# A change to a kernel

A Trainium2 kernel in Tile for eight cores. Each change is traced through the code before it is run; then its result is given, and at the end why.

## The inputs

From the reference program:

~~~python
D_MODEL = 1024
BATCH = 1
SEQ = 256
DEPTH = 2
GRID_W = 64
CTX_LEN = 256
N_MIXERS = 2
N_ATTN_LAYERS = (DEPTH + 1) // 2
N_LRU_LAYERS = DEPTH // 2
HEAD_DIM = 64
N_HEADS = 16
N_KV_HEADS = 4
GROUP = N_HEADS // N_KV_HEADS
WINDOW = 128
ATTN_BLOCK = 128
ROPE_THETA = 10000.0
D_RNN = 1280
LRU_BLOCKS = 16
LRU_BLOCK_W = D_RNN // LRU_BLOCKS
CONV_W = 4
CONV_LEFT = 2
LRU_C = 8.0
N_EXPERTS = 64
TOP_K = 8
N_GROUPS = 8
TOPK_GROUPS = 4
D_EXPERT = 256
ROUTED_SCALE = 2.5
MOE_BLOCK = 128
RMS_EPS = 1e-6
kernel_name = 'hybrid_swa_sink_rglru_moe_dit'
~~~

The reference program's inputs, by name, type and shape, before any split over the cores:

~~~text
x: bfloat16 [1, 256, 1024]
c: bfloat16 [1, 1024]
ctx: bfloat16 [1, 256, 1024]
c_ctx: bfloat16 [1024]
ada_w: bfloat16 [2, 1024, 6144]
ada_b: bfloat16 [2, 6144]
norm1_g: bfloat16 [2, 1024]
norm2_g: bfloat16 [2, 1024]
attn_w_qkv: bfloat16 [1, 1024, 1536]
attn_w_o: bfloat16 [1, 1024, 1024]
attn_sink: bfloat16 [1, 16]
lru_w_in: bfloat16 [1, 1024, 2560]
lru_conv_w: bfloat16 [1, 4, 1280]
lru_conv_b: bfloat16 [1, 1280]
lru_wa: bfloat16 [1, 2, 16, 80, 80]
lru_ba: bfloat16 [1, 2, 1280]
lru_wx: bfloat16 [1, 2, 16, 80, 80]
lru_bx: bfloat16 [1, 2, 1280]
lru_lam: bfloat16 [1, 2, 1280]
lru_w_out: bfloat16 [1, 1280, 1024]
moe_router_w: bfloat16 [2, 1024, 64]
moe_router_bias: bfloat16 [2, 64]
moe_w_gate: bfloat16 [2, 64, 1024, 256]
moe_w_up: bfloat16 [2, 64, 1024, 256]
moe_w_down: bfloat16 [2, 64, 256, 1024]
shared_w_gate: bfloat16 [2, 1024, 256]
shared_w_up: bfloat16 [2, 1024, 256]
shared_w_down: bfloat16 [2, 256, 1024]
final_g: bfloat16 [1024]
~~~

## The kernel

This version passes the check below. Parts that the changes do not touch are left out, as marked.

~~~python
import numpy as np
import concourse.bass as bass
from concourse import mybir
BF = mybir.dt.bfloat16
F32 = mybir.dt.float32
I32 = mybir.dt.int32
AF = mybir.ActivationFunctionType
OP = mybir.AluOpType
AX = mybir.AxisListType
ALL = [list(range(8))]
# ... lines 11 to 16 stand in the diff
        "ada_b": (None, CORES),
        "moe_w_gate": (None, CORES, None, None),
        "moe_w_up": (None, CORES, None, None),
        "moe_w_down": (None, CORES, None, None),
        "lru_conv_w": (None, None, CORES),
        "lru_conv_b": (None, CORES),
# ... lines 23 to 29 left out
def _tables():
    inv = np.exp(-np.log(10000.0) * np.arange(16, dtype=np.float32) / 16)
    t = np.arange(256)
    row, col = (t // 64).astype(np.float32), (t % 64).astype(np.float32)
    cs = np.zeros((2, 128, 256), np.float32)
    for p in range(128):
        d = p % 64
        ang = (row if d < 32 else col) * inv[d % 16]
        cs[0, p], cs[1, p] = np.cos(ang), np.sin(ang)
    rot = np.zeros((128, 128), np.float32)
    for m in range(128):
        if m % 32 < 16:
            rot[m + 16, m] = -1.0
        else:
            rot[m - 16, m] = 1.0
    i = np.arange(128)
# ... lines 46 to 52 stand in the diff
    cs_np, cm_np = _tables()
    cs_d = nc.inline_tensor(cs_np, name="ropecs")
    cm_d = nc.inline_tensor(cm_np, name="cmats")
    with (
        tc.sbuf_pool(name="sb", bufs=1) as sb,
        tc.sbuf_pool(name="wt", bufs=1) as wt,
        tc.sbuf_pool(name="work", bufs=1) as wk,
        tc.psum_pool(name="psum", bufs=1) as pp,
# ... lines 61 to 67 stand in the diff
        nc.sync.dma_start(out=rowsA[0:8, :], in_=ins["c"][0, :].rearrange("(c p) -> c p", p=128))
        nc.sync.dma_start(out=rowsA[8:16, :], in_=ins["c_ctx"][:].rearrange("(c p) -> c p", p=128))
        ada = []
        for l in range(2):
            ada.append([])
        def load_ada(l):
            for h in range(2):
                t = wt.tile([128, 4, 768], BF, tag="wgu", bufs=6, name=f"ada{l}{h}")
                nc.sync.dma_start(out=t[:], in_=ins["ada_w"][l].rearrange("(c p) n -> p c n", p=128)[:, 4 * h:4 * h + 4])
                ada[l].append(t)
        load_ada(0)
        for l in range(2):
            nc.scalar.dma_start(out=rowsA[16 + 6 * l:22 + 6 * l, :], in_=ins["ada_b"][l].rearrange("(c p) -> c p", p=128))
            nc.scalar.dma_start(out=rowsA[28 + 8 * l:36 + 8 * l, :], in_=ins["norm1_g"][l].rearrange("(c p) -> c p", p=128))
            nc.scalar.dma_start(out=rowsA[44 + 8 * l:52 + 8 * l, :], in_=ins["norm2_g"][l].rearrange("(c p) -> c p", p=128))
        nc.scalar.dma_start(out=rowsA[60:68, :], in_=ins["final_g"][:].rearrange("(c p) -> c p", p=128))
# ... lines 84 to 107 stand in the diff
        rw = sb.tile([128, 2, 8, 64], BF, name="rw")
        for l in range(2):
            nc.scalar.dma_start(out=rw[:, l], in_=ins["moe_router_w"][l].rearrange("(c p) n -> p c n", p=128))
        rowsB = sb.tile([32, 80], BF, name="rowsB")
        nc.vector.memset(rowsB[:], 0.0)
        nc.scalar.dma_start(out=rowsB[0:8, :], in_=ins["lru_conv_w"][0].rearrange("j (n c) -> (j n) c", c=80))
        nc.scalar.dma_start(out=rowsB[8:10, :], in_=ins["lru_conv_b"][0].rearrange("(n c) -> n c", c=80))
        nc.scalar.dma_start(out=rowsB[10:14, :], in_=ins["lru_ba"][0].rearrange("d (n c) -> (d n) c", c=80))
        nc.scalar.dma_start(out=rowsB[14:18, :], in_=ins["lru_bx"][0].rearrange("d (n c) -> (d n) c", c=80))
        nc.scalar.dma_start(out=rowsB[18:22, :], in_=ins["lru_lam"][0].rearrange("d (n c) -> (d n) c", c=80))
        wgate = sb.tile([80, 2, 2, 2, 80], BF, name="wgate")
        for d in range(2):
            nc.scalar.dma_start(out=wgate[:, 0, d], in_=ins["lru_wa"][0, d].rearrange("n c e -> c n e"))
            nc.scalar.dma_start(out=wgate[:, 1, d], in_=ins["lru_wx"][0, d].rearrange("n c e -> c n e"))
        wo = []
        for h in range(2):
            wo.append(wt.tile([128, 4, 1024], BF, tag="wgu", bufs=6, name=f"wo{h}"))
            nc.sync.dma_start(out=wo[h][:], in_=ins["attn_w_o"][0].rearrange("(c p) n -> p c n", p=128)[:, 4 * h:4 * h + 4])
        sgu, sdn = [], []
        for l in range(2):
            sdn.append(wt.tile([128, 2, 1024], BF, tag="sdn", bufs=1, name=f"sdn{l}"))
        def load_shared(l):
            sgu.append(wt.tile([128, 8, 512], BF, tag="wgu", bufs=6, name=f"sgu{l}"))
# ... lines 131 to 137 stand in the diff
            nc.sync.dma_start(out=t[:, :, 256:512], in_=ins["moe_w_up"][l, e].rearrange("(c p) n -> p c n", p=128))
            wgu[l, e] = t
        def load_dn(l, e):
            t = wt.tile([128, 2, 1024], BF, tag="wdn", bufs=8, name=f"wdn{l}_{e}")
            nc.sync.dma_start(out=t[:], in_=ins["moe_w_down"][l, e].rearrange("(c p) n -> p c n", p=128))
            wdn[l, e] = t
        load_shared(0)
        for e in range(8):
# ... lines 146 to 151 stand in the diff
            nc.sync.dma_start(out=win[:, :, g], in_=ins["lru_w_in"][0].rearrange("(c p) n -> p c n", p=128)[:, :, bass.ds(pid * 160 + 1280 * g, 160)])
        wout = wt.tile([80, 2, 1024], BF, name="wout")
        nc.sync.dma_start(out=wout[:], in_=ins["lru_w_out"][0].rearrange("(n c) d -> c n d", c=80))
        load_shared(1)
        for e in range(8):
# ... lines 157 to 169 stand in the diff
        nc.tensor.transpose(pA[:], rowsA[:], idb)
        colA = sb.tile([128, 68], F32, name="colA")
        nc.vector.tensor_copy(out=colA[:], in_=pA[:, 0:68])
        pB = ps([80, 32], BF)
        nc.tensor.transpose(pB[:], rowsB[:], idb[0:32, 0:32])
# ... lines 175 to 177 left out
        nc.scalar.activation(kk[:], colB[:, 18:22], AF.Exp, scale=-1.0)
        nc.scalar.activation(kk[:], kk[:], AF.Ln, bias=1.0)
        hk = sb.tile([80, 4], F32, name="hk")
        nhk = sb.tile([80, 4], F32, name="nhk")
        nc.vector.tensor_scalar(out=hk[:], in0=kk[:], scalar1=-4.0, scalar2=None, op0=OP.mult)
        nc.vector.tensor_scalar(out=nhk[:], in0=kk[:], scalar1=4.0, scalar2=None, op0=OP.mult)
        hb = sb.tile([80, 8], F32, name="hb")
# ... lines 185 to 195 left out
        def ada_layer(l):
            pm = ps([128, 6, 4])
            for j in range(6):
                for c in range(8):
                    nc.tensor.matmul(pm[:, j, :], ada[l][c // 4][:, c % 4, 128 * j:128 * j + 128], s4[:, c, :], start=(c == 0), stop=(c == 7))
            ml = sb.tile([128, 6, 2], F32, name=f"ml{l}")
            nc.vector.tensor_tensor(out=ml[:], in0=pm[:, :, 0:2], in1=colA[:, 16 + 6 * l:22 + 6 * l].unsqueeze(2).to_broadcast([128, 6, 2]), op=OP.add)
            nc.vector.tensor_tensor(out=ml[:], in0=pm[:, :, 2:4], in1=ml[:], op=OP.add)
            md = sb.tile([128, 8, 12], F32, name=f"mod{l}")
            gather(md, ml[:].rearrange("p a b -> p (a b)"))
            mv = md[:].rearrange("p r (a b) -> p (r a) b", b=2)
            mods.append(mv)
        def gather(dst, src):
            with tc.collective(replica_groups=ALL, shared_outs=[dst[:]], sems=1) as cc:
                (s,) = cc.sems
                inc = cc.remote_dma_broadcast_einops(dst[:], src, remote_sem=s, repeat="R p f -> S p R f")
                cc.wait_inc(s, inc, acquire=[dst[:]])
        def alltoall(dst, src):
            with tc.collective(replica_groups=ALL, shared_outs=[dst[:]], sems=1) as cc:
                (s,) = cc.sems
                inc = cc.remote_dma_broadcast_einops(dst[:], src, remote_sem=s, rearrange="R p S f -> S p R f")
                cc.wait_inc(s, inc, acquire=[dst[:]])
# ... lines 218 to 235 left out
        xn = sb.tile([128, 4, 1024], BF, name="xn", tag="xn")
# ... lines 237 to 244 left out
        hT = sb.tile([128, 8, 512], BF, tag="hT", name="hT")
        for i in range(4):
            pt = ps([128, 8, 128], BF, tag="t", bufs=2)
            v = 0 if i < 2 else 1
            for c in range(8):
                nc.tensor.transpose(pt[:, c, :], xn[:, i, 128 * c:128 * c + 128], idb)
            for c in range(8):
                dst = hT[:, c, 128 * i:128 * i + 128]
                if c % 2 == 0:
                    nc.vector.tensor_scalar(out=dst, in0=pt[:, c, :], scalar1=A1[:, c, v:v + 1], scalar2=mods[0][:, c, v:v + 1], op0=OP.mult, op1=OP.add)
                else:
                    nc.scalar.activation(dst, pt[:, c, :], AF.Identity, scale=A1[:, c, v:v + 1], bias=mods[0][:, c, v:v + 1])
        xr = sb.tile([128, 8, 64], F32, name="xr", tag="xa")
        pt = ps([128, 8, 128], BF, tag="t", bufs=2)
        for c in range(8):
            nc.tensor.transpose(pt[:, c, 0:64], xo[:, 128 * c:128 * c + 128], idb[0:64, 0:64])
        nc.vector.tensor_copy(out=xr[:], in_=pt[:, :, 0:64])
        qk = []
        for nm, w in (("q", wq), ("k", wkk)):
# ... lines 264 to 270 stand in the diff
            t1 = wk.tile([128, 256], F32, name="rp1")
            t2 = wk.tile([128, 256], F32, name="rp2")
            nc.vector.tensor_tensor(out=t1[:], in0=pq[:, 0:256], in1=cs[:, 0, :], op=OP.mult)
            nc.vector.tensor_tensor(out=t2[:], in0=pr[:], in1=cs[:, 1, :], op=OP.mult)
            nc.vector.tensor_tensor(out=raw[:, 0:256], in0=t1[:], in1=t2[:], op=OP.add)
            qk.append(raw)
        qT, kT = qk
        vv = sb.tile([128, 4, 64], BF, name="vv")
        pv = ps([128, 4, 64])
        for i in range(4):
# ... lines 281 to 287 stand in the diff
                isx = u < 2
                k0, nk = (0, 512) if isx else (256, 256)
                S = ps([128, 512], tag="s", bufs=2)
                nc.tensor.matmul(S[:, 0:nk], qT[hs, 128 * u:128 * u + 128], kT[hs, k0:k0 + nk], start=True, stop=not isx)
                if isx:
                    mc = 128 if u == 0 else 0
                    nc.tensor.matmul(S[:, mc:mc + 128], idb, msk[:, 128 * u:128 * u + 128], start=False, stop=True)
                st = wk.tile([128, 4], F32, name="st", bufs=3)
                P = wk.tile([128, 512], BF, name="P", bufs=2)
                nc.vector.reduce_max(out=st[:, 0:1], in_=S[:, 0:nk], axis=AX.X)
                nc.vector.tensor_scalar(out=st[:, 0:1], in0=st[:, 0:1], scalar1=0.125, scalar2=sinkf[:, hh:hh + 1], op0=OP.mult, op1=OP.max)
                nc.vector.tensor_scalar(out=st[:, 1:2], in0=st[:, 0:1], scalar1=-1.0, scalar2=None, op0=OP.mult)
                nc.scalar.activation(P[:, 0:nk], S[:, 0:nk], AF.Exp, scale=0.125, bias=st[:, 1:2], accum_out=st[:, 2:3])
                nc.scalar.activation(st[:, 3:4], st[:, 1:2], AF.Exp, bias=sinkf[:, hh:hh + 1])
# ... lines 302 to 306 left out
                for kc in range(n):
                    nc.tensor.transpose(pt[:, kc, :], P[:, 128 * kc:128 * kc + 128], idb)
                PT = wk.tile([128, 4, 128], BF, name="PT", bufs=2)
                nc.scalar.copy(PT[:, 0:n], pt[:, 0:n])
                po = ps([128, 128])
                for kc in range(n):
                    nc.tensor.matmul(po[hs, :], vv[:, k0 // 128 + kc, :], PT[:, kc, :], start=(kc == 0), stop=(kc == n - 1))
                ub = u % 2
                o0 = 0 if isx else 32
                nc.vector.tensor_copy(out=oT[hs, 4 * ub:4 * ub + 4, o0:o0 + 32], in_=po[hs, :].rearrange("p (a b) -> p a b", b=32))
        oR = sb.tile([128, 8, 64], BF, name="oR")
        alltoall(oR, oT[:])
        py = ps([128, 8, 64])
        for m in range(8):
            for r in range(8):
# ... lines 322 to 335 stand in the diff
                nc.tensor.matmul(pm[:], ones[:], sq[:, c, :], start=(c == 0), stop=(c == 7))
            ms = wk.tile([128, T], F32, name="ms" + str(T))
# ... lines 338 to 344 stand in the diff
            n = T // nv
# ... lines 346 to 361 stand in the diff
            for i, hx in enumerate((hb16, hlo)):
                for c in range(8):
                    nc.tensor.matmul(pl[:], hx[:, c, :], rw[:, l, c, :], start=(i + c == 0), stop=(i == 1 and c == 7))
            sco = wk.tile([T, 64], F32, name=f"sco{l}")
            nc.scalar.activation(sco[:], pl[:], AF.Tanh, scale=0.5)
            nc.vector.tensor_scalar(out=sco[:], in0=sco[:], scalar1=0.5, scalar2=0.5, op0=OP.mult, op1=OP.add)
            se = wk.tile([T, 64], F32, name=f"se{l}")
            nc.vector.tensor_tensor(out=se[:], in0=sco[:], in1=rbias[0:T, l, :], op=OP.add)
            g8 = wk.tile([T, 8, 8], F32, name=f"g8{l}")
            for g in range(8):
                nc.vector.max(out=g8[:, g, :], in_=se[:, 8 * g:8 * g + 8])
# ... lines 373 to 380 stand in the diff
            nc.vector.max(out=t8[:, 0:8], in_=se[:])
# ... lines 382 to 396 stand in the diff
                    nc.tensor.matmul(pg[:, j, :], sgu[l][:, c, 128 * j:128 * j + 128], hb16[:, c, :], start=(c == 0), stop=(c == 7))
            sg = wk.tile([128, 2, T], F32, name=f"sg{l}")
            nc.scalar.activation(sg[:], pg[:, 0:2, :], AF.Silu)
            sact = wk.tile([128, 2, T], BF, name=f"sact{l}")
            nc.vector.tensor_tensor(out=sact[:], in0=sg[:], in1=pg[:, 2:4, :], op=OP.mult)
            pd = ps([128, 8, T])
# ... lines 403 to 443 stand in the diff
            return resid(x_in, fsh[:], l, 5, nv, T, f"xmoe{l}")
        x1 = resid(xr[:], py[:], 0, 2, 2, 64, "x1")
        x2 = moe(0, x1[:], 2, 64)
        ada_layer(1)
# ... lines 448 to 461 stand in the diff
                nc.tensor.matmul(pg[:], win[:, c, 0, 80 * n:80 * n + 80], hv[:, c, :, 0:32], start=(c == 0), stop=(c == 7))
            pu = ps([80, 2, 256], tag="s", bufs=2)
            for sgm in range(2):
                for c in range(8):
                    nc.tensor.matmul(pu[:, sgm, :].rearrange("p (r t) -> p r t", t=32), win[:, c, 1, 80 * n:80 * n + 80], hv[:, c, :, 32 * sgm:32 * sgm + 32], start=(c == 0), stop=(c == 7))
            nc.scalar.activation(uf[:, n], pu[:], AF.Identity, scale=colB[:, 4 + n:5 + n], bias=colB[:, 8 + n:9 + n])
            for j, o in ((0, -2), (1, -1), (3, 1)):
                a, b = max(0, -o), 256 - max(0, o)
                nc.vector.scalar_tensor_tensor(out=uf[:, n, :, a:b], in0=pu[:, :, a + o:b + o], scalar=colB[:, 2 * j + n:2 * j + n + 1],
                                               in1=uf[:, n, :, a:b], op0=OP.mult, op1=OP.add)
            nc.gpsimd.tensor_copy(out=ub[:, n, :], in_=uf[:, n].rearrange("p s t -> p (s t)"))
            pgf = pg[:].rearrange("p r t -> p (r t)")
            g2 = wk.tile([80, 256], F32, name="g2")
            g3 = wk.tile([80, 256], F32, name="g3")
            nc.scalar.activation(g2[:], pgf, AF.Square)
            nc.vector.tensor_scalar(out=g2[:], in0=g2[:], scalar1=0.044715, scalar2=1.0, op0=OP.mult, op1=OP.add)
            nc.vector.tensor_tensor(out=g3[:], in0=g2[:], in1=pgf, op=OP.mult)
# ... lines 479 to 484 stand in the diff
        hhf = sb.tile([80, 4, 512], F32, name="hhf", tag="hT")
        for n in range(2):
            uff = uf[:, n].rearrange("p s t -> p (s t)")
            for d in range(2):
                i4 = 2 * d + n
                pr = ps([80, 512], tag="t", bufs=2)
# ... lines 491 to 512 stand in the diff
                nc.vector.tensor_tensor_scan(out=hh[:, 0:256], data0=aa[:, 0:256], data1=ti[:, 0:256], initial=hh[:, 511:512], op0=OP.mult, op1=OP.add)
# ... lines 514 to 531 stand in the diff
            nc.tensor.matmul(py2[:].rearrange("p m t -> p (m t)"), idb, yrcv[:, r, :], start=(r == 0), stop=(r == 7))
        x3 = resid(x2[:, :, 0:32], py2[:], 1, 2, 1, 32, "x3")
        x4 = moe(1, x3[:], 1, 32)
        fo = rms(x4[:], 32, "fo")
        fb = sb.tile([128, 8, 32], BF, name="fb")
        nc.vector.tensor_tensor(out=fb[:], in0=fo[:], in1=colA[:, 60:68].unsqueeze(2).to_broadcast([128, 8, 32]), op=OP.mult)
        pt = ps([32, 8, 128], BF, tag="t", bufs=2)
        for c in range(8):
            nc.tensor.transpose(pt[:, c, :], fb[:, c, :], idb)
        on = sb.tile([32, 1024], BF, name="on")
        nc.vector.tensor_copy(out=on[:], in_=pt[:].rearrange("p c t -> p (c t)"))
        for h in range(2):
            og = sb.tile([32, 8, 512], BF, name=f"og{h}", tag="X" if h else "xn")
            gather(og, on[:, 512 * h:512 * h + 512])
            nc.sync.dma_start(out=outs[0][0].rearrange("(r p) d -> p r d", p=32)[:, :, 512 * h:512 * h + 512], in_=og[:])
~~~

## The check

Each version is built for the chip and then run in the instruction-level simulator with its race detector on. The run must end, and the outputs must be finite and agree with the reference within bounds. A version can fail by a data race, a semaphore race, a deadlock, NaN or inf, wrong values, a read of memory that it has not written, or a refusal by the build. The simulator fills memory that was never written with NaN and refuses most reads of bytes that still belong to an earlier tile. Tile gives a tile its slot at its first write; tiles of one tag take their slots in the order in which the code first writes them, while other ready work may be reordered; a deadlock over slots is found when the kernel is built.

## Change 1, to the kernel above

~~~diff
--- before.py
+++ after.py
@@ -11,6 +11,8 @@
 CORES = ("core_a", "core_b", "hbm")
 EPS = 1e-6
 BIG = 1.0e30
+CAP = (128, 112)
+EXTRA = (True, False)
 def input_shard_spec():
     return {
         "ada_w": (None, None, CORES),
@@ -46,7 +48,8 @@
     msk = np.zeros((128, 256), np.float32)
     msk[:, 0:128] = np.where(i[None, :] <= i[:, None], 0.0, -BIG)
     msk[:, 128:256] = np.where(i[None, :] >= i[:, None], 0.0, -BIG)
-    return cs, np.concatenate([np.eye(128, dtype=np.float32), rot, msk], axis=1)
+    tri = (i[:, None] <= i[None, :]).astype(np.float32)
+    return cs, np.concatenate([np.eye(128, dtype=np.float32), rot, msk, tri], axis=1)
 def kernel(tc, ins, outs):
     nc = tc.nc
     pid = nc.partition_id()
@@ -61,7 +64,7 @@
     ):
         def ps(shape, dt=F32, tag="m", bufs=3):
             return pp.tile(shape, dt, tag=tag, bufs=bufs, name="ps_" + tag)
-        cmf = sb.tile([128, 512], F32, name="cmf", tag="act4")
+        cmf = sb.tile([128, 640], F32, name="cmf", tag="fx")
         nc.scalar.dma_start(out=cmf[:], in_=cm_d[:, :])
         rowsA = sb.tile([128, 128], BF, name="rowsA")
         nc.vector.memset(rowsA[:], 0.0)
@@ -84,24 +87,22 @@
         X = sb.tile([128, 4, 1024], BF, name="X", tag="X")
         nc.sync.dma_start(out=X[:, 0:2], in_=ins["x"][0].rearrange("(i p) d -> p i d", p=128))
         nc.sync.dma_start(out=X[:, 2:4], in_=ins["ctx"][0].rearrange("(i p) d -> p i d", p=128))
-        xo = sb.tile([64, 1024], BF, name="xo", tag="act3")
+        xo = sb.tile([64, 1024], BF, name="xo", tag="on")
         nc.sync.dma_start(out=xo[0:32, :], in_=ins["x"][0, bass.ds(pid * 32, 32), :])
         nc.sync.dma_start(out=xo[32:64, :], in_=ins["ctx"][0, bass.ds(pid * 32, 32), :])
         wqkv = ins["attn_w_qkv"][0].rearrange("(c p) n -> p c n", p=128)
-        wq = sb.tile([128, 8, 128], BF, name="wq", tag="act0")
-        wkk = sb.tile([128, 8, 128], BF, name="wkk", tag="act1")
-        wv = sb.tile([128, 8, 64], BF, name="wv", tag="act7")
+        wq = sb.tile([128, 8, 128], BF, name="wq", tag="yb9")
+        wkk = sb.tile([128, 8, 128], BF, name="wkk", tag="xb")
+        wv = sb.tile([128, 8, 64], BF, name="wv", tag="PTb")
         kvh = pid // 2
         nc.sync.dma_start(out=wq[:], in_=wqkv[:, :, bass.ds(pid * 128, 128)])
         nc.sync.dma_start(out=wkk[:, :, 0:64], in_=wqkv[:, :, bass.ds(kvh * 64 + 1024, 64)])
         nc.sync.dma_start(out=wkk[:, :, 64:128], in_=wqkv[:, :, bass.ds(kvh * 64 + 1024, 64)])
         nc.sync.dma_start(out=wv[:], in_=wqkv[:, :, bass.ds(kvh * 64 + 1280, 64)])
-        cs = sb.tile([128, 2, 256], F32, name="cs", tag="act2")
+        cs = sb.tile([128, 2, 256], F32, name="cs", tag="gel")
         nc.scalar.dma_start(out=cs[:], in_=cs_d.rearrange("a p t -> p a t"))
         sink = sb.tile([128, 2], BF, name="sink")
         nc.scalar.dma_start(out=sink[:], in_=ins["attn_sink"][0:1, bass.ds(pid * 2, 2)].to_broadcast([128, 2]))
-        sel8 = sb.tile([64, 8], F32, name="sel8")
-        nc.scalar.dma_start(out=sel8[:], in_=cm_d[0:64, bass.ds(pid * 8, 8)])
         rbias = sb.tile([64, 2, 64], BF, name="rbias")
         for l in range(2):
             nc.scalar.dma_start(out=rbias[:, l, :], in_=ins["moe_router_bias"][l:l + 1, :].to_broadcast([64, 64]))
@@ -131,7 +132,9 @@
             nc.sync.dma_start(out=sgu[l][:, :, 0:256], in_=ins["shared_w_gate"][l].rearrange("(c p) n -> p c n", p=128))
             nc.sync.dma_start(out=sgu[l][:, :, 256:512], in_=ins["shared_w_up"][l].rearrange("(c p) n -> p c n", p=128))
             nc.sync.dma_start(out=sdn[l][:], in_=ins["shared_w_down"][l].rearrange("(c p) n -> p c n", p=128))
-        wgu, wdn = {}, {}
+        wgu, wdn, stgs = {}, {}, []
+        def stage(l):
+            stgs.append((wt.tile([128, 8, 512], BF, tag="wgu", bufs=6, name=f"stgu{l}"), wt.tile([128, 2, 1024], BF, tag="wdn", bufs=8, name=f"stdn{l}")))
         def load_gu(l, e):
             t = wt.tile([128, 8, 512], BF, tag="wgu", bufs=6, name=f"wgu{l}_{e}")
             nc.sync.dma_start(out=t[:, :, 0:256], in_=ins["moe_w_gate"][l, e].rearrange("(c p) n -> p c n", p=128))
@@ -146,6 +149,7 @@
             load_gu(0, e)
         for e in range(8):
             load_dn(0, e)
+        stage(0)
         load_ada(1)
         win = wt.tile([128, 8, 2, 160], BF, name="win")
         for g in range(2):
@@ -157,13 +161,16 @@
             load_gu(1, e)
         for e in range(8):
             load_dn(1, e)
-        cm = sb.tile([128, 512], BF, name="cm")
+        stage(1)
+        cm = sb.tile([128, 640], BF, name="cm")
         nc.vector.tensor_copy(out=cm[:], in_=cmf[:])
-        idb, rot, msk = cm[:, 0:128], cm[:, 128:256], cm[:, 256:512]
+        idb, rot, msk, tri = cm[:, 0:128], cm[:, 128:256], cm[:, 256:512], cm[:, 512:640]
         ones = sb.tile([128, 128], BF, name="ones")
         nc.vector.memset(ones[:], 1.0)
-        sel = sb.tile([64, 8, 128], BF, name="sel")
-        nc.vector.tensor_copy(out=sel[:], in_=sel8[:].unsqueeze(2).to_broadcast([64, 8, 128]))
+        iota1 = sb.tile([128, 256], BF, name="iota1")
+        nc.gpsimd.iota(iota1[:], [[1, 256]], base=1, channel_multiplier=0, allow_small_or_imprecise_dtypes=True)
+        iota8 = sb.tile([128, 8], F32, name="iota8")
+        nc.gpsimd.iota(iota8[:], [[1, 8]], base=0, channel_multiplier=0, allow_small_or_imprecise_dtypes=True)
         sinkf = sb.tile([128, 2], F32, name="sinkf")
         nc.vector.tensor_copy(out=sinkf[:], in_=sink[:])
         pA = ps([128, 128], BF)
@@ -264,7 +271,7 @@
             pq = ps([128, 512])
             for c in range(8):
                 nc.tensor.matmul(pq[:], w[:, c, :], hT[:, c, :], start=(c == 0), stop=(c == 7))
-            raw = sb.tile([128, 512], BF, name=nm + "raw", tag="act5" if nm == "q" else "act6")
+            raw = sb.tile([128, 512], BF, name=nm + "raw", tag="Pb" if nm == "q" else "hn")
             nc.scalar.copy(raw[:], pq[:])
             pr = ps([128, 256])
             nc.tensor.matmul(pr[:], rot, raw[:, 0:256], start=True, stop=True)
@@ -281,7 +288,7 @@
             for c in range(8):
                 nc.tensor.matmul(pv[:, i, :], hT[:, c, 128 * i:128 * i + 128], wv[:, c, :], start=(c == 0), stop=(c == 7))
         nc.scalar.copy(vv[:], pv[:])
-        oT = sb.tile([128, 8, 64], BF, name="oT")
+        oT = sb.tile([128, 8, 64], BF, name="oT", tag="oT")
         for hh in range(2):
             hs = slice(64 * hh, 64 * hh + 64)
             for u in range(4):
@@ -322,14 +329,14 @@
                 nc.tensor.matmul(py[:, m, :], wo[r // 4][:, r % 4, 128 * m:128 * m + 128], oR[:, r, :], start=(r == 0), stop=(r == 7))
         def resid(x_in, y, l, gs, nv, T, nm):
             n = T // nv
-            t = wk.tile([128, 8, T], F32, name="rt" + str(T))
+            t = wk.tile([128, 8, T], F32, tag="rt", name="rt" + str(T))
             nc.vector.tensor_tensor(out=t[:].rearrange("p c (v n) -> p c v n", v=nv), in0=y.rearrange("p c (v n) -> p c v n", v=nv),
                                     in1=bc(mods[l][:, 8 * gs:8 * gs + 8, 0:nv], nv, n), op=OP.mult)
-            o = sb.tile([128, 8, T], F32, name=nm, tag="xa" if nm == "xmoe0" else nm)
+            o = sb.tile([128, 8, T], F32, name=nm, tag="xa" if nm[:4] == "xmoe" else "x1")
             nc.vector.tensor_tensor(out=o[:], in0=t[:], in1=x_in, op=OP.add)
             return o
         def rms(x, T, nm):
-            sq = wk.tile([128, 8, T], BF, name="sq" + str(T))
+            sq = wk.tile([128, 8, T], BF, tag="sq", name="sq" + str(T))
             nc.vector.tensor_tensor(out=sq[:], in0=x, in1=x, op=OP.mult)
             pm = ps([128, T])
             for c in range(8):
@@ -338,7 +345,7 @@
             nc.vector.tensor_scalar(out=ms[:], in0=pm[:], scalar1=1.0 / 1024, scalar2=EPS, op0=OP.mult, op1=OP.add)
             r = wk.tile([128, T], F32, name="rr" + str(T))
             rsqrt(r[:], ms[:], [128, T], "rq" + str(T))
-            o = sb.tile([128, 8, T], F32, tag="rms" + str(T), name=nm)
+            o = sb.tile([128, 8, T], F32, tag="rms", name=nm)
             nc.vector.tensor_tensor(out=o[:], in0=x, in1=r[:].unsqueeze(1).to_broadcast([128, 8, T]), op=OP.mult)
             return o
         def modulate(h, A, sh, nv, T):
@@ -346,16 +353,70 @@
             v = h[:].rearrange("p c (v n) -> p c v n", v=nv)
             nc.vector.tensor_tensor(out=v, in0=v, in1=bc(A, nv, n), op=OP.mult)
             nc.vector.tensor_tensor(out=v, in0=v, in1=bc(sh, nv, n), op=OP.add)
+        def swiglu_block(xg, wg, wd, C, wcol, nm, y):
+            p_ = ps([128, 4, C], tag="s", bufs=2)
+            for j in range(4):
+                for c in range(8):
+                    nc.tensor.matmul(p_[:, j, :], wg[:, c, 128 * j:128 * j + 128], xg(c), start=(c == 0), stop=(c == 7))
+            sg_ = wk.tile([128, 2, C], BF, name="sge", bufs=2)
+            nc.scalar.activation(sg_[:], p_[:, 0:2, :], AF.Silu)
+            act = sb.tile([128, 2, C], BF, tag="acte", bufs=6, name="act" + nm)
+            nc.vector.tensor_tensor(out=act[:], in0=sg_[:], in1=p_[:, 2:4, :], op=OP.mult)
+            for h in range(2):
+                q_ = ps([C, 512], tag="t", bufs=2)
+                for j in range(2):
+                    nc.tensor.matmul(q_[:], act[:, j, :], wd[:, j, 512 * h:512 * h + 512], start=(j == 0), stop=(j == 1))
+                if h == 0:
+                    nc.scalar.activation(y[:, 0:512], q_[:], AF.Copy, scale=wcol)
+                else:
+                    nc.vector.tensor_scalar(out=y[:, 512:1024], in0=q_[:], scalar1=wcol, scalar2=None, op0=OP.mult)
+        def one_block(l, e, pos, wcol, iot, hall, NT, C, stg, nm):
+            nc.sync.dma_start(out=stg[0][:, :, 0:256], in_=ins["moe_w_gate"][l, bass.ds(e, 1)].rearrange("o (c p) n -> p (o c) n", p=128))
+            nc.sync.dma_start(out=stg[0][:, :, 256:512], in_=ins["moe_w_up"][l, bass.ds(e, 1)].rearrange("o (c p) n -> p (o c) n", p=128))
+            nc.sync.dma_start(out=stg[1][:], in_=ins["moe_w_down"][l, bass.ds(e, 1)].rearrange("o (c p) n -> p (o c) n", p=128))
+            Pb = sb.tile([128, NT, C], BF, tag="Pb", name="Pb" + nm)
+            for t in range(NT):
+                nc.vector.tensor_scalar(out=Pb[:, t, :], in0=iot, scalar1=pos[:, t:t + 1], scalar2=None, op0=OP.is_equal)
+            xb = sb.tile([128, 8, C], BF, tag="xb", name="xb" + nm)
+            for h in range(2):
+                p_ = ps([128, 4, C])
+                for c in range(4):
+                    for t in range(NT):
+                        nc.tensor.matmul(p_[:, c, :], hall[:, t, 512 * h + 128 * c:512 * h + 128 * c + 128], Pb[:, t, :], start=(t == 0), stop=(t == NT - 1))
+                nc.vector.tensor_copy(out=xb[:, 4 * h:4 * h + 4, :], in_=p_[:])
+            pw_ = ps([C, 1], tag="t", bufs=2)
+            for t in range(NT):
+                nc.tensor.matmul(pw_[:], Pb[:, t, :], wcol[:, t:t + 1], start=(t == 0), stop=(t == NT - 1))
+            wb = wk.tile([C, 1], F32, name="wb" + nm)
+            nc.vector.tensor_copy(out=wb[:], in_=pw_[:])
+            PTb = sb.tile([C, NT, 128], BF, tag="PTb", name="PTb" + nm)
+            pt_ = ps([C, NT, 128], BF)
+            for t in range(NT):
+                nc.tensor.transpose(pt_[:, t, :], Pb[:, t, :], idb)
+            nc.vector.tensor_copy(out=PTb[:], in_=pt_[:])
+            yb_ = sb.tile([C, 1024], BF, tag="yb9", name="yb" + nm)
+            swiglu_block(lambda c: xb[:, c, :], stg[0], stg[1], C, wb[:], nm, yb_)
+            return yb_, PTb
         def moe(l, x_in, nv, T):
             N = 8 * T
+            NT = N // 128
+            C = CAP[l]
             A2 = amul(l, 44 + 8 * l, 4, f"A2_{l}")
             h = rms(x_in, T, f"h2_{l}")
             modulate(h, A2[:, :, 0:nv], mods[l][:, 24:32, 0:nv], nv, T)
-            hb16 = sb.tile([128, 8, T], BF, name=f"h2b{l}")
+            hb16 = sb.tile([128, 8, T], BF, name=f"h2b{l}", tag="h2b0")
             nc.vector.tensor_copy(out=hb16[:], in_=h[:])
-            hall = sb.tile([128, 8, 8 * T], BF, tag="hT", name=f"hall{l}")
-            gather(hall, hb16[:].rearrange("p c t -> p (c t)"))
-            hv = hall[:].rearrange("p r (c t) -> p c r t", t=T)
+            hn = sb.tile([T, 1024], BF, name=f"hn{l}", tag="hn")
+            for i in range(2):
+                pt_ = ps([T, 4, 128], BF, tag="t", bufs=2)
+                for c in range(4):
+                    nc.tensor.transpose(pt_[:, c, :], hb16[:, 4 * i + c, :], idb)
+                (nc.vector.tensor_copy if i else nc.scalar.copy)(out=hn[:, 512 * i:512 * i + 512], in_=pt_[:].rearrange("t c p -> t (c p)"))
+            hall = sb.tile([128, NT, 1024], BF, tag="hT", name=f"hall{l}")
+            with tc.collective(replica_groups=ALL, shared_outs=[hall[:]], sems=1) as cc:
+                (s,) = cc.sems
+                inc = cc.remote_dma_broadcast_einops(hall[:], hn[:], remote_sem=s, repeat="R (t p) f -> S (R p) t f", sizes={"p": 16})
+                cc.wait_inc(s, inc, acquire=[hall[:]])
             pl = ps([T, 64])
             hlo = wk.tile([128, 8, T], BF, name="hlo")
             nc.vector.tensor_tensor(out=hlo[:], in0=h[:], in1=hb16[:], op=OP.subtract)
@@ -373,8 +434,7 @@
             gsc = wk.tile([T, 3, 8], F32, name=f"gsc{l}")
             nc.vector.tensor_tensor(out=gsc[:, 0, :], in0=g8[:, :, 0], in1=g8[:, :, 1], op=OP.add)
             nc.vector.max(out=gsc[:, 1, :], in_=gsc[:, 0, :])
-            nc.vector.tensor_scalar(out=gsc[:, 2, :], in0=gsc[:, 0, :], scalar1=gsc[:, 1, 3:4], scalar2=None, op0=OP.is_ge)
-            nc.vector.tensor_scalar(out=gsc[:, 2, :], in0=gsc[:, 2, :], scalar1=BIG, scalar2=-BIG, op0=OP.mult, op1=OP.add)
+            nc.vector.tensor_scalar(out=gsc[:, 2, :], in0=gsc[:, 0, :], scalar1=gsc[:, 1, 3:4], scalar2=-BIG, op0=OP.is_lt, op1=OP.mult)
             sev = se[:].rearrange("t (g e) -> t g e", e=8)
             nc.vector.tensor_tensor(out=sev, in0=sev, in1=gsc[:, 2, :].unsqueeze(2).to_broadcast([T, 8, 8]), op=OP.add)
             t8 = wk.tile([T, 10], F32, name=f"t8{l}")
@@ -382,15 +442,29 @@
             wsel = wk.tile([T, 64], F32, name=f"wsel{l}")
             nc.vector.scalar_tensor_tensor(out=wsel[:], in0=se[:], scalar=t8[:, 7:8], in1=sco[:], op0=OP.is_ge, op1=OP.mult, accum_out=t8[:, 8:9])
             nc.vector.reciprocal(out=t8[:, 9:10], in_=t8[:, 8:9])
-            wn = wk.tile([T, 64], BF, name=f"wn{l}")
+            wn = sb.tile([T, 64], BF, name=f"wn{l}")
             nc.vector.tensor_scalar(out=wn[:], in0=wsel[:], scalar1=t8[:, 9:10], scalar2=2.5, op0=OP.mult, op1=OP.mult)
-            pw = ps([64, T], BF)
-            nc.tensor.transpose(pw[:], wn[:], idb[0:T, 0:T])
-            wTm = sb.tile([64, T], BF, name=f"wT{l}")
-            nc.vector.tensor_copy(out=wTm[:], in_=pw[:])
-            wall = sb.tile([64, 8, T], BF, name=f"wall{l}")
-            gather(wall, wTm[:])
-            wallf = wall[:].rearrange("p r t -> p (r t)")
+            wr = sb.tile([128, NT, 8], BF, name=f"wr{l}")
+            with tc.collective(replica_groups=ALL, shared_outs=[wr[:]], sems=1) as cc:
+                (s,) = cc.sems
+                inc = cc.remote_dma_broadcast_einops(wr[:], wn[:], remote_sem=s, rearrange="R (t p) (S e) -> S (R p) t e", sizes={"p": 16, "e": 8})
+                cc.wait_inc(s, inc, acquire=[wr[:]])
+            M = wk.tile([128, NT, 8], BF, name=f"M{l}")
+            nc.vector.tensor_scalar(out=M[:], in0=wr[:], scalar1=0.0, scalar2=None, op0=OP.is_gt)
+            pq = ps([128, NT + 1, 8])
+            for t in range(NT):
+                for u in range(t):
+                    nc.tensor.matmul(pq[:, t, :], ones[:], M[:, u, :], start=(u == 0), stop=False)
+                nc.tensor.matmul(pq[:, t, :], tri, M[:, t, :], start=(t == 0), stop=True)
+            for t in range(NT):
+                nc.tensor.matmul(pq[:, NT, :], ones[:], M[:, t, :], start=(t == 0), stop=(t == NT - 1))
+            pos = sb.tile([128, NT, 8], F32, name=f"pos{l}")
+            nc.vector.tensor_tensor(out=pos[:], in0=pq[:, 0:NT, :], in1=M[:], op=OP.mult)
+            P = sb.tile([128, NT, 8, C], BF, tag="X", name=f"P{l}")
+            PT = sb.tile([C, 8, NT, 128], BF, tag="xn", name=f"PT{l}")
+            for e in range(8):
+                for t in range(NT):
+                    (nc.vector if (e + t) % 4 else nc.gpsimd).tensor_scalar(out=P[:, t, e, :], in0=iota1[:, 0:C], scalar1=pos[:, t, e:e + 1], scalar2=None, op0=OP.is_equal)
             pg = ps([128, 4, T])
             for j in range(4):
                 for c in range(8):
@@ -403,41 +477,98 @@
             for m in range(8):
                 for c in range(2):
                     nc.tensor.matmul(pd[:, m, :], sdn[l][:, c, 128 * m:128 * m + 128], sact[:, c, :], start=(c == 0), stop=(c == 1))
-            fsh = sb.tile([128, 8, T], F32, name=f"fsh{l}")
+            fsh = sb.tile([128, 8, T], F32, name=f"fsh{l}", tag="fsh")
             nc.vector.tensor_copy(out=fsh[:], in_=pd[:])
-            acts = []
-            for e in range(8):
-                pwb = ps([128, N], tag="m")
-                nc.tensor.matmul(pwb[:], sel[:, e, :], wallf, start=True, stop=True)
-                wb = wk.tile([128, N], BF, name=f"wb{l}", bufs=2)
-                nc.scalar.copy(wb[:], pwb[:])
-                act = sb.tile([128, 2, N], BF, tag=f"act{e}", name=f"act{l}_{e}")
-                for j in range(2):
-                    pgu = []
-                    for q in range(2):
-                        p_ = ps([128, 8, T], tag="t" if q else "s", bufs=2)
-                        k0 = 256 * q + 128 * j
-                        for c in range(8):
-                            nc.tensor.matmul(p_[:], wgu[l, e][:, c, k0:k0 + 128], hv[:, c], start=(c == 0), stop=(c == 7))
-                        pgu.append(p_[:].rearrange("p r t -> p (r t)"))
-                    sg_ = wk.tile([128, N], BF, name=f"sge{l}", bufs=2)
-                    nc.scalar.activation(sg_[:], pgu[0], AF.Silu)
-                    nc.vector.tensor_tensor(out=sg_[:], in0=sg_[:], in1=pgu[1], op=OP.mult)
-                    nc.vector.tensor_tensor(out=act[:, j, :], in0=sg_[:], in1=wb[:], op=OP.mult)
-                acts.append(act)
+            cnt = wk.tile([128, 8], F32, name=f"cnt{l}")
+            nc.vector.tensor_copy(out=cnt[:], in_=pq[:, NT, :])
+            rem = wk.tile([128, 8], F32, name=f"rem{l}")
+            r1 = wk.tile([128, 4], F32, name=f"r1{l}")
+            ri = sb.tile([128, 2], I32, name=f"ri{l}")
+            hot = wk.tile([128, 8], F32, name=f"hot{l}")
+            nc.vector.scalar_tensor_tensor(out=rem[:], in0=cnt[:], scalar=8.0, in1=iota8[:], op0=OP.mult, op1=OP.add)
+            nc.vector.tensor_reduce(out=r1[:, 0:1], in_=rem[:], op=OP.max, axis=AX.X)
+            nc.vector.tensor_scalar(out=hot[:], in0=rem[:], scalar1=r1[:, 0:1], scalar2=None, op0=OP.is_equal)
+            nc.vector.scalar_tensor_tensor(out=rem[:], in0=hot[:], scalar=-float(C) if EXTRA[l] else 0.0, in1=cnt[:], op0=OP.mult, op1=OP.add)
+            nc.vector.tensor_reduce(out=r1[:, 1:2], in_=rem[:], op=OP.max, axis=AX.X)
+            nc.vector.tensor_scalar(out=ri[:, 0:1], in0=r1[:, 1:2], scalar1=float(C), scalar2=None, op0=OP.is_gt)
+            stg = stgs[l]
+            if EXTRA[l]:
+                nc.vector.tensor_tensor(out=rem[:], in0=hot[:], in1=iota8[:], op=OP.mult)
+                nc.vector.tensor_reduce(out=r1[:, 2:3], in_=rem[:], op=OP.max, axis=AX.X)
+                nc.vector.tensor_copy(out=ri[:, 1:2], in_=r1[:, 2:3])
+                hb_ = hot[:].unsqueeze(1).to_broadcast([128, NT, 8])
+                ph = wk.tile([128, NT, 8], F32, name=f"ph{l}")
+                pos9 = wk.tile([128, NT], F32, name=f"pos9{l}")
+                nc.vector.tensor_tensor(out=ph[:], in0=pos[:], in1=hb_, op=OP.mult)
+                nc.vector.tensor_reduce(out=pos9[:], in_=ph[:], op=OP.max, axis=AX.X)
+                wh = wk.tile([128, NT, 8], F32, name=f"wh{l}")
+                w9 = wk.tile([128, NT], BF, name=f"w9{l}")
+                nc.vector.tensor_tensor(out=wh[:], in0=wr[:], in1=hb_, op=OP.mult)
+                nc.vector.tensor_reduce(out=w9[:], in_=wh[:], op=OP.max, axis=AX.X)
+            wsl = wk.tile([C, 8], F32, name=f"wsl{l}")
+            ys = []
+            for g in range(2):
+                xg = sb.tile([128, 8, 4, C], BF, tag="xg", bufs=2, name=f"xg{l}{g}")
+                for c in range(8):
+                    p_ = ps([128, 4, C])
+                    for t in range(NT):
+                        nc.tensor.matmul(p_[:], hall[:, t, 128 * c:128 * c + 128], P[:, t, 4 * g:4 * g + 4, :], start=(t == 0), stop=(t == NT - 1))
+                    (nc.vector.tensor_copy if c % 2 else nc.scalar.copy)(out=xg[:, c], in_=p_[:])
+                pw_ = ps([C, 4], tag="f", bufs=1)
+                for e in range(4):
+                    for t in range(NT):
+                        nc.tensor.matmul(pw_[:, e:e + 1], P[:, t, 4 * g + e, :], wr[:, t, 4 * g + e:4 * g + e + 1], start=(t == 0), stop=(t == NT - 1))
+                nc.vector.tensor_copy(out=wsl[:, 4 * g:4 * g + 4], in_=pw_[:])
+                for e in range(4):
+                    pt_ = ps([C, NT, 128], BF, tag="f", bufs=1)
+                    for t in range(NT):
+                        nc.tensor.transpose(pt_[:, t, :], P[:, t, 4 * g + e, :], idb)
+                    nc.any.tensor_copy(out=PT[:, 4 * g + e], in_=pt_[:])
+                yg = sb.tile([C, 4, 1024], BF, tag="xg", bufs=2, name=f"yg{l}{g}")
+                for e in range(4):
+                    swiglu_block(lambda c: xg[:, c, e, :], wgu[l, 4 * g + e], wdn[l, 4 * g + e], C, wsl[:, 4 * g + e:4 * g + e + 1], f"{l}_{4 * g + e}", yg[:, e])
+                    ys.append((yg[:, e], PT[:, 4 * g + e]))
+            if EXTRA[l]:
+                er = nc.values_load(ri[0:1, 1:2], engines=[mybir.EngineType.SP], min_val=0, max_val=7)
+                y9, PT9 = one_block(l, er, pos9, w9, iota1[:, C:2 * C], hall, NT, C, stg, f"9{l}")
+                ys.append((y9[:], PT9[:]))
+            fx = sb.tile([128, 8, N], BF, tag="fx", name=f"fx{l}")
+            nc.gpsimd.memset(fx[:], 0.0)
+            flag = nc.values_load(ri[0:1, 0:1], min_val=0, max_val=1)
+            with tc.If(flag > 0):
+                posf = wk.tile([128, NT, 8], F32, name=f"posf{l}")
+                wrf = wk.tile([128, NT, 8], BF, name=f"wrf{l}")
+                nc.vector.tensor_copy(out=wrf[:], in_=wr[:])
+                if EXTRA[l]:
+                    nc.vector.tensor_scalar(out=posf[:], in0=pos[:], scalar1=float(2 * C), scalar2=10000.0, op0=OP.is_le, op1=OP.mult)
+                    nc.vector.tensor_tensor(out=posf[:], in0=posf[:], in1=hb_, op=OP.mult)
+                    nc.vector.tensor_tensor(out=posf[:], in0=posf[:], in1=pos[:], op=OP.add)
+                else:
+                    nc.vector.tensor_copy(out=posf[:], in_=pos[:])
+                for w in range(1, -(-N // C)):
+                    with tc.For_i(0, 8, 1) as i:
+                        pw1 = wk.tile([128, NT], F32, name=f"pw1{l}")
+                        nc.vector.tensor_scalar(out=pw1[:], in0=posf[:, :, bass.ds(i, 1)].rearrange("p t o -> p (t o)"), scalar1=-float(C * w), scalar2=None, op0=OP.add)
+                        ww1 = wk.tile([128, NT], BF, name=f"ww1{l}")
+                        nc.vector.tensor_copy(out=ww1[:], in_=wrf[:, :, bass.ds(i, 1)].rearrange("p t o -> p (t o)"))
+                        yf, PTf = one_block(l, i, pw1, ww1, iota1[:, 0:C], hall, NT, C, stg, f"f{l}")
+                        for m in range(8):
+                            p_ = ps([128, N])
+                            nc.tensor.matmul(p_[:], yf[:, 128 * m:128 * m + 128], PTf[:].rearrange("s t k -> s (t k)"), start=True, stop=True)
+                            nc.vector.tensor_tensor(out=fx[:, m, :], in0=fx[:, m, :], in1=p_[:], op=OP.add)
             pf = pp.tile([128, 8, T], F32, tag="f", bufs=1, name=f"pf{l}")
+            snd2 = sb.tile([128, 2, 8, 4, T], BF, name=f"snd{l}", tag="X")
+            rcv2 = sb.tile([128, 2, 8, 4 * T], BF, name=f"rcv{l}", tag="hT")
             for half in range(2):
-                snd = sb.tile([128, 8, 4, T], BF, name=f"snd{l}{half}", tag="snd1" if half else "X")
+                snd, rcv = snd2[:, half], rcv2[:, half]
                 for mm in range(4):
                     m = 4 * half + mm
-                    p_ = ps([128, 8, T], tag="m")
-                    for e in range(8):
-                        for c in range(2):
-                            nc.tensor.matmul(p_[:].rearrange("p r t -> p (r t)"), wdn[l, e][:, c, 128 * m:128 * m + 128], acts[e][:, c, :],
-                                             start=(e == 0 and c == 0), stop=(e == 7 and c == 1))
-                    nc.any.tensor_copy(out=snd[:, :, mm, :], in_=p_[:])
-                rcv = sb.tile([128, 8, 4 * T], BF, name=f"rcv{l}{half}", tag="rcv1" if half else "xn")
-                alltoall(rcv, snd[:].rearrange("p s m t -> p s (m t)"))
+                    p_ = ps([128, NT, 8, 16])
+                    for i, (y, pt_) in enumerate(ys):
+                        nc.tensor.matmul(p_[:], y[:, 128 * m:128 * m + 128], pt_, start=(i == 0), stop=(i == len(ys) - 1))
+                    nc.vector.tensor_tensor(out=snd[:, :, mm, :].rearrange("p s (t q) -> p t s q", q=16), in0=p_[:],
+                                            in1=fx[:, m, :].rearrange("p (t s q) -> p t s q", t=NT, s=8), op=OP.add)
+                alltoall(rcv, snd.rearrange("p s m t -> p s (m t)"))
                 for r in range(8):
                     nc.tensor.matmul(pf[:, 4 * half:4 * half + 4, :].rearrange("p m t -> p (m t)"), idb, rcv[:, r, :], start=(r == 0), stop=(r == 7))
             nc.vector.tensor_tensor(out=fsh[:], in0=fsh[:], in1=pf[:], op=OP.add)
@@ -448,14 +579,14 @@
         A1b = amul(1, 36, 1, "A1_1")
         h = rms(x2[:], 64, "h1_1")
         modulate(h, A1b[:], mods[1][:, 0:8, :], 2, 64)
-        hb16 = sb.tile([128, 8, 64], BF, name="h1b")
+        hb16 = sb.tile([128, 8, 64], BF, name="h1b", tag="h2b0")
         nc.vector.tensor_copy(out=hb16[:], in_=h[:])
         hall = sb.tile([128, 8, 512], BF, tag="hT", name="hall_l")
         gather(hall, hb16[:].rearrange("p c t -> p (c t)"))
         hv = hall[:].rearrange("p r (c t) -> p c r t", t=64)
         gel = sb.tile([80, 2, 256], F32, name="gel")
-        uf = sb.tile([80, 2, 2, 256], F32, name="uf")
-        ub = sb.tile([80, 2, 512], BF, name="ub")
+        uf = sb.tile([80, 2, 2, 256], F32, name="uf", tag="fx")
+        ub = sb.tile([80, 2, 512], BF, name="ub", tag="hn")
         for n in range(2):
             pg = ps([80, 8, 32])
             for c in range(8):
@@ -479,6 +610,8 @@
             nc.scalar.activation(g3[:], g3[:], AF.Tanh, scale=0.7978845608028654)
             nc.vector.scalar_tensor_tensor(out=gel[:, n, :], in0=g3[:], scalar=1.0, in1=pgf, op0=OP.add, op1=OP.mult)
         hs = {}
+        tra = sb.tile([80, 4, 512], F32, tag="xg", bufs=2, name="tra")
+        tia = sb.tile([80, 4, 512], F32, tag="xg", bufs=2, name="tia")
         parts = []
         aaf = sb.tile([80, 4, 512], F32, name="aaf", tag="X")
         vvf = sb.tile([80, 4, 512], F32, name="vvf", tag="xn")
@@ -491,22 +624,22 @@
                 nc.tensor.matmul(pr[:], wgate[:, 0, d, n, :], ub[:, n, :], start=True, stop=True)
                 pi = ps([80, 512], tag="s", bufs=2)
                 nc.tensor.matmul(pi[:], wgate[:, 1, d, n, :], ub[:, n, :], start=True, stop=True)
-                tr = sb.tile([80, 512], F32, name=f"tr{i4}", tag=f"act{i4}")
-                ti = sb.tile([80, 512], F32, name=f"ti{i4}", tag=f"act{4 + i4}")
-                nc.scalar.activation(tr[:], pr[:], AF.Tanh, scale=0.5, bias=hb[:, i4:i4 + 1])
-                nc.scalar.activation(ti[:], pi[:], AF.Tanh, scale=0.5, bias=hb[:, 4 + i4:5 + i4])
+                tr = tra[:, i4]
+                ti = tia[:, i4]
+                nc.scalar.activation(tr, pr[:], AF.Tanh, scale=0.5, bias=hb[:, i4:i4 + 1])
+                nc.scalar.activation(ti, pi[:], AF.Tanh, scale=0.5, bias=hb[:, 4 + i4:5 + i4])
                 aa = aaf[:, i4, :]
-                nc.scalar.activation(aa, tr[:], AF.Exp, scale=hk[:, i4:i4 + 1], bias=hk[:, i4:i4 + 1])
-                nc.scalar.activation(tr[:], tr[:], AF.Tanh, scale=nhk[:, i4:i4 + 1], bias=nhk[:, i4:i4 + 1])
+                nc.scalar.activation(aa, tr, AF.Exp, scale=hk[:, i4:i4 + 1], bias=hk[:, i4:i4 + 1])
+                nc.scalar.activation(tr, tr, AF.Tanh, scale=nhk[:, i4:i4 + 1], bias=nhk[:, i4:i4 + 1])
                 vv_ = vvf[:, i4, :]
                 nc.vector.tensor_tensor(out=vv_, in0=aa, in1=aa, op=OP.mult)
-                nc.vector.scalar_tensor_tensor(out=vv_, in0=vv_, scalar=1.0, in1=tr[:], op0=OP.add, op1=OP.mult)
-                nc.vector.scalar_tensor_tensor(out=ti[:], in0=ti[:], scalar=1.0, in1=uff, op0=OP.add, op1=OP.mult)
+                nc.vector.scalar_tensor_tensor(out=vv_, in0=vv_, scalar=1.0, in1=tr, op0=OP.add, op1=OP.mult)
+                nc.vector.scalar_tensor_tensor(out=ti, in0=ti, scalar=1.0, in1=uff, op0=OP.add, op1=OP.mult)
                 parts.append((n, d, aa, ti, vv_))
         for n, d, aa, ti, vv_ in parts:
             i4 = 2 * d + n
             nc.scalar.activation(vv_, vv_, AF.Sqrt)
-            nc.vector.scalar_tensor_tensor(out=ti[:], in0=vv_, scalar=0.5, in1=ti[:], op0=OP.mult, op1=OP.mult)
+            nc.vector.scalar_tensor_tensor(out=ti, in0=vv_, scalar=0.5, in1=ti, op0=OP.mult, op1=OP.mult)
             hh = hhf[:, i4, :]
             if d == 0:
                 nc.vector.tensor_tensor_scan(out=hh[:, 256:512], data0=aa[:, 256:512], data1=ti[:, 256:512], initial=0.0, op0=OP.mult, op1=OP.add)
@@ -514,18 +647,18 @@
             else:
                 nc.vector.tensor_tensor_scan(out=hh[:, ::-1], data0=aa[:, ::-1], data1=ti[:, ::-1], initial=0.0, op0=OP.mult, op1=OP.add)
             hs[n, d] = hh
-        yb = sb.tile([80, 2, 256], BF, name="yb")
+        yb = sb.tile([80, 2, 256], BF, name="yb", tag="oT")
         for n in range(2):
             t = wk.tile([80, 256], F32, name="hsum")
             nc.vector.tensor_tensor(out=t[:], in0=hs[n, 0][:, 0:256], in1=hs[n, 1][:, 0:256], op=OP.add)
             nc.vector.scalar_tensor_tensor(out=yb[:, n, :], in0=t[:], scalar=0.5, in1=gel[:, n, :], op0=OP.mult, op1=OP.mult)
-        ysnd = sb.tile([128, 8, 8, 32], BF, name="ysnd", tag="snd1")
+        ysnd = sb.tile([128, 8, 8, 32], BF, name="ysnd", tag="X")
         for m in range(8):
             p_ = ps([128, 8, 32])
             for n in range(2):
                 nc.tensor.matmul(p_[:].rearrange("p r t -> p (r t)"), wout[:, n, 128 * m:128 * m + 128], yb[:, n, :], start=(n == 0), stop=(n == 1))
             nc.any.tensor_copy(out=ysnd[:, :, m, :], in_=p_[:])
-        yrcv = sb.tile([128, 8, 256], BF, name="yrcv", tag="rcv1")
+        yrcv = sb.tile([128, 8, 256], BF, name="yrcv", tag="hT")
         alltoall(yrcv, ysnd[:].rearrange("p s m t -> p s (m t)"))
         py2 = ps([128, 8, 32])
         for r in range(8):
~~~

### Trace

1. The hunks in order.
 - Constants: `CAP = (128, 112)`, `EXTRA = (True, False)`; `tri` is appended to the constant table, so `cmf` and `cm` grow to 640 columns, `cmf` under tag "fx".
 - Retagging of layer-0 buffers: `xo` to "on", `wq` to "yb9", `wkk` to "xb", `wv` to "PTb", `cs` to "gel", q/k raw to "Pb"/"hn", `oT` to "oT". `sel8` and `sel` go; `iota1` and `iota8` come.
 - `stage(l)`: one more "wgu" tile (bufs=6) and one more "wdn" tile (bufs=8) per layer.
 - `resid` and `rms`: shared tags "rt", "sq", "rms", "x1", "xa".
 - New `swiglu_block` and `one_block`; PSUM tags "s", "t", "m"; SBUF "acte", "Pb", "xb", "PTb", "yb9".
 - `moe`: token-major `hall`, weights `wr`, positions by `tri`, one-hot `P` (tag "X") and `PT` (tag "xn"), `xg`/`yg` (tag "xg", bufs=2), an extra block, a conditional fallback into `fx`, one send and one receive tile in halves.
 - LRU layer: `tra` and `tia` under "xg", other buffers under shared tags.

2. Constants. `cm[:, 512:640]` is `tri`, and the table has 128+128+256+128 = 640 columns. `iota1` holds 1 to 256, all exact in bf16. `iota1[:, C:2 * C]` for C=128 is columns 128 to 255. This closes.

3. Positions. For NT=4, `pq` is [128, 5, 8]: 40 fp32, 160 bytes, in one bank. The t=0 group is the `tri` matmul alone with start and stop. For t=3, three `ones` matmuls precede the `tri` matmul, which stops the group. The groups run one after another, so no open group loses its bits to another's start. `M` zeroes the positions of unselected tokens, and `iota1` starts at 1, so a zero matches no slot. This closes.

4. Banks and engines. "m" 3, "s" 2, "t" 2 and "f" 1 make eight banks. `[128, 4, C]` is 512 fp32 at C=128, exactly one bank. The GpSimd compares `(nc.vector if (e + t) % 4 else nc.gpsimd)` read `iota1` and `pos`, both SBUF, and write `P` in SBUF. The Trainium skill's PSUM page bars GpSimd from PSUM, which these do not touch. `pos` is a 4-byte scalar operand.

5. Slots of tag "f". `pw_`, then four `pt_` tiles per group, then `pf`. Each is copied out before the next is first written, so one slot suffices.

6. Tag "xg", bufs=2, layer 0. Question: how many of its tiles are live together? First writes in code order:
 - `xg00`: written by the copies `out=xg[:, c]` of g=0; takes slot A.
 - `yg00`: written in `swiglu_block(..., yg[:, e])` of g=0; takes slot B while `xg00` is still read.
 - After expert 3 of g=0, `xg00` is finished and A is free.
 - `xg01`: written by the gather of g=1; takes A.
 - `yg01`: first written by `nc.scalar.activation(y[:, 0:512], q_[:], ...)` for e=0 of g=1; it needs a slot.

7. Who can free a slot for `yg01`? Slot A holds `xg01`. Its last readers are the `xg(c)` matmuls of expert 3 in g=1. Expert 0's output write does not by itself stop those matmuls, because "acte" has six buffers. Experts 1 to 3 might be scheduled ahead as far as PSUM lets them. Each expert, however, takes two `q_` tiles of tag "t" (bufs=2), and those are released only by the writes into `yg`. The order of those writes does not matter for the gate and up matmuls of experts 1 to 3: they need only "s" tiles, which are released by `nc.scalar.activation(sg_[:], ...)` and the multiply into `act`. Four `act` tiles of g=1 fit the six "acte" buffers once g=0's are released. So `xg01` can finish before any `yg01` write, provided other ready work is moved ahead.

8. Step 7 shows that A could free for `yg01` if the scheduler reorders that far: `yg00` stays in B, `yg01` takes A. The suspicion therefore does not close as a certain cycle. If engine order is held close to the code, the write of `yg01` waits for A, and A waits for later matmuls on TensorE. Those stand behind e=0's down matmuls, which need only "t" slots: h=0 and h=1 of e=0 fill both. Expert 1's down matmuls would then wait for "t" in front of expert 2's gate matmuls, so a reordering on TensorE is needed. This stays a possible failure.

9. Tag "wgu", bufs=6, the staging tile. `stage(0)` calls `wt.tile(..., name=f"stgu{l}")` between `load_dn(0, e)` and `load_ada(1)`, but writes nothing. The slot comes at the first write: `nc.sync.dma_start(out=stg[0][:, :, 0:256], ...)` in `one_block`, called from `moe(0, ...)`. In code order that write follows every load written earlier. The sequence of first writes is: ada00, ada01, wo0, wo1, sgu0 (5), wgu0_0 to wgu0_7 (13), ada10, ada11 (15), sgu1 (16), wgu1_0 to wgu1_7 (24), stgu0 (25), stgu1.

10. Slots by hand. Tile 24, `wgu1_7`, must be written before tile 25, and each new tile needs one of the earlier holders to be released. At tile 24, at most six of the first 24 may be live. The readers of the late ones:
 - sgu1 and wgu1_0 to wgu1_7 are read only in `moe(1, ...)`, nine tiles against six slots.
 - So at most six of those nine can be resident before `moe(1)` starts releasing. `wgu1_5` needs a seventh slot: sgu1, wgu1_0 to wgu1_4 fill all six.
 - `moe(1)` reads `x3`, which comes from `x2 = moe(0, x1[:], 2, 64)`.
 - `moe(0)` has EXTRA true, so `ys.append((y9[:], PT9[:]))` puts the extra block in every `p_` sum, and `y9` is made from `stg[0]` and `stg[1]`.
 - `stg[0]` is stgu0, behind `wgu1_7`, behind `wgu1_5`.
 The cycle is closed: stgu0 → wgu1_7 → release of a layer-1 tile by `moe(1)` → `x2` → `y9` → stgu0. No reordering of other work breaks it, because the order within a tag follows the writes.

11. Tag "wdn", bufs=8. First writes: wdn0_0 to wdn0_7, wdn1_0 to wdn1_7, then stdn0. When wdn1_7 is placed, all eight slots hold layer-1 tiles, read only in `moe(1)`. stdn0 waits for one of them, and `y9` of `moe(0)` waits for stdn0. A second, independent cycle results.

12. Remaining places. Before the change, no "wgu" or "wdn" tile was first written after the layer-1 loads, so the cycle is new. The tags "X" (X, P0, snd0, aaf) and "hT" (hT, hall0, rcv0, hall_l) are each taken after the previous tile's last reader. The fallback's mask, `is_le` 2C times 10000, removes only positions that the extra block covers. `h2b0`, `hn` and `oT` serve successive owners.

13. Weighing. The staging tiles of steps 9 to 11 deadlock on every schedule, since the slot is not reserved by the `tile()` call in `stage`. Step 8 is a further possible deadlock of the same kind. Both belong to slot allocation, so the cycle should be reported when the kernel is built, before any value is compared. The expected result is a deadlock.

Verdict before the run: it deadlocks (chance of passing: 3 in 100).

### Result

The version deadlocked.

~~~text
concourse.bass_interp.DeadlockException: Deadlock detected!
Tile rcv0_2161 (needed by I-2206, InstRemoteDMABroadcastHostgenTriggerAnt from kernel.py::221) is waiting for a slot of tag 'hT' of pool 'sb' (bufs=1); all of that tag's slots are held by hall0_854.
Tile wgu1_3_239 (needed by I-240, InstDMACopy from kernel.py::140) is waiting for a slot of tag 'wgu' of pool 'wt' (bufs=6); all of that tag's slots are held by ada10_217, ada11_219, sgu1_226, wgu1_0_230, wgu1_1_233, wgu1_2_236.
If the tiles on a line above must be live at the same time, raise bufs= for their tag or give some of them another tag.
Core 0, ins I-243, InstDMACopy from kernel.py::140 deadlocked waiting for instruction I-240, InstDMACopy from kernel.py::140 to start in instruction I-243
Core 0, ins I-244, InstDMACopy from kernel.py::141 deadlocked waiting for instruction I-240, InstDMACopy from kernel.py::140 to start in instruction I-244
Core 0, ins I-246, InstDMACopy from kernel.py::140 deadlocked waiting for instruction I-243, InstDMACopy from kernel.py::140 to start in instruction I-246
Core 0, ins I-247, InstDMACopy from kernel.py::141 deadlocked waiting for instruction I-243, InstDMACopy from kernel.py::140 to start in instruction I-247
Core 0, ins I-1596, InstDMACopy from kernel.py::374 deadlocked waiting for instruction I-252, InstDMACopy from kernel.py::140 to start in instruction I-1596
Core 0, ins I-1597, InstDMACopy from kernel.py::375 deadlocked waiting for instruction I-252, InstDMACopy from kernels/tile_ow
~~~

## Trying a fix

Steps 9 to 11 found it: I-1596, line 374's gate load, awaits I-252, wgu1_7; the queue stops at wgu1_3 with ada10 and ada11 still held. hall0, read in the fallback, keeps rcv0 out. The fallback's yf and PTf likewise await y9 and PT9; dead tags serve them.

~~~diff
--- before.py
+++ after.py
@@ -136,4 +136,6 @@
         def stage(l):
             stgs.append((wt.tile([128, 8, 512], BF, tag="wgu", bufs=6, name=f"stgu{l}"), wt.tile([128, 2, 1024], BF, tag="wdn", bufs=8, name=f"stdn{l}")))
+            for s_ in stgs[l]:
+                nc.gpsimd.memset(s_[:, 0, 0:2], 0.0)
         def load_gu(l, e):
             t = wt.tile([128, 8, 512], BF, tag="wgu", bufs=6, name=f"wgu{l}_{e}")
@@ -390,10 +392,10 @@
             wb = wk.tile([C, 1], F32, name="wb" + nm)
             nc.vector.tensor_copy(out=wb[:], in_=pw_[:])
-            PTb = sb.tile([C, NT, 128], BF, tag="PTb", name="PTb" + nm)
+            PTb = sb.tile([C, NT, 128], BF, tag="PTb" if nm[0] == "9" else "gel", name="PTb" + nm)
             pt_ = ps([C, NT, 128], BF)
             for t in range(NT):
                 nc.tensor.transpose(pt_[:, t, :], Pb[:, t, :], idb)
             nc.vector.tensor_copy(out=PTb[:], in_=pt_[:])
-            yb_ = sb.tile([C, 1024], BF, tag="yb9", name="yb" + nm)
+            yb_ = sb.tile([C, 1024], BF, tag="yb9" if nm[0] == "9" else "on", name="yb" + nm)
             swiglu_block(lambda c: xb[:, c, :], stg[0], stg[1], C, wb[:], nm, yb_)
             return yb_, PTb
~~~

The memsets put stgu0 and stdn0 ahead of ada10 and wdn1_0, so they need only releases by layer-0 readers. One slot fewer remains for later loads, which follow in order. Tags "on" and "gel" are idle at each fallback and hold 2 KiB, enough for 2 KiB and 1 KiB, so no space is added. The collectives on the two halves of rcv0 and the dynamic loads remain untested and could hide another fault. Chance of passing: 66 in 100.

The patched version passed the check.

The patch cures the fault: each staging tile is first written where `stage` stands, and the layer-0 fallback's outputs no longer share tags with `y9` and `PT9`. The retags were not run alone, so the run does not prove them needed, nor show that the fallback was taken; the patched version was not run on a chip. `stgu0` and `stdn0` each withhold a slot from the layer-1 loads until the layer-0 fallback is over.

## Why change 1 failed

Tile gives a slot at the first write, in code order within a tag; the check states this rule. A tile declared early and written late therefore stands behind every load written in between. The kernel before the change had no such tile on "wgu" or "wdn": its last first writes there were the layer-1 loads.

For the second fault the rule is that a tile written before a conditional, and whose last reader cannot be scheduled before that conditional, keeps its slot throughout it, so a tile of the same tag with one slot cannot be written inside. Before the change there was no conditional.

On a chip. The build stops while the instructions are being ordered, so no program exists and nothing reaches a chip.

The trace in hindsight. Steps 9 to 11 decided it; the reported waits on "wgu" lie on a cycle through `stgu0`, but it first closes through `ada_layer(1)` and not, as in step 10, through `moe(1)`. Step 10 is false in "sgu1, wgu1_0 to wgu1_4 fill all six": the two ada tiles still hold slots. They are read after `moe(0, ...)`, and the `pm` tile of `ada_layer(1)` follows the send loop's "m" tiles, which wait for `y9`.

Step 11's "wdn" cycle is not in the printed part of the message. By count, eight layer-1 tiles precede `stdn0`; the patched version puts its first write ahead of them. Step 8's "xg" doubt is settled: the patched version keeps those lines and builds.

The trace missed the cycle over "yb9" and "PTb" in layer 0's fallback. It closes because the send loop's matmuls read `y9` and `PT9` into `p_` tiles that are freed only by adds that read `fx`. Step 12 is also inexact on the mask: `is_le` 2C moves the hot expert's positions 1 to C too, which is harmless because the first block covers them and no later window matches them.

To carry over. When a tile is declared early but first written late, list its tag's first writes in code order, count slots at that write, and check that enough holders to place it and the tiles before it are released by readers that, with their own PSUM tag order, do not depend on the late tile.
